# A change to a kernel

A Trainium2 kernel in Tile. Each change is traced through the code before it is run; then its result is given, and at the end why.

## The inputs

From the reference program:

~~~python
D_MODEL = 1024
BATCH = 1
SEQ = 128
DEPTH = 2
DEC_BATCH = 1
DEC_SEQ = 512
PAST_LEN = 128
GRID_W = 64
N_DIRS = 2
D_A = D_MODEL // 4
RW_HEAD = 64
H_A = D_A // RW_HEAD
LORA_W = 64
LORA_A = 64
LORA_G = 128
D_B = D_MODEL // 2
DIFF_DH = 64
H_B = D_B // (2 * DIFF_DH)
D_C = D_MODEL // 4
HY_ORDER = 2
HY_DIRS = 2
HY_BANDS = 16
HY_EMB = 1 + 2 * HY_BANDS
HY_FFN = 64
HY_TARGET = 1e-2
HY_SHORT_PCT = 0.3
HY_LONG_PCT = 1.5
D_FF = 4 * D_MODEL
ROPE_BASE = 10000.0
Q_BLOCK = 128
RMS_EPS = 1e-6
GN_EPS = 64e-5
COL_SIZES = (3 * D_A, 2 * LORA_W, 2 * LORA_A, LORA_G, D_B, D_B, D_B, 3 * D_C)
IN_COLS = sum(COL_SIZES)
kernel_name = 'hybrid_rwkv7_diffattn_hyena_dit_step'
_first_inputs = setup_inputs
_narrow_inputs = setup_inputs
~~~

The reference program's inputs, by name, type and shape:

~~~text
x_prompt: float32 [1, 128, 1024]
x_sample: float32 [1, 512, 1024]
state_rwkv: float32 [1, 2, 2, 4, 64, 64]
cache_k: float32 [1, 2, 128, 4, 2, 64]
cache_v: float32 [1, 2, 128, 4, 128]
c: float32 [1, 1024]
c_ctx: float32 [1024]
w_mod: float32 [2, 1024, 6144]
b_mod: float32 [2, 6144]
g_mix_pre: float32 [2, 1024]
g_mix_post: float32 [2, 1024]
g_ffn_pre: float32 [2, 1024]
g_ffn_post: float32 [2, 1024]
w_in: float32 [2, 1024, 3456]
rwkv_conv: float32 [2, 3, 768]
rwkv_w0: float32 [2, 2, 256]
rwkv_w2: float32 [2, 2, 64, 256]
rwkv_a0: float32 [2, 2, 256]
rwkv_a2: float32 [2, 2, 64, 256]
rwkv_g2: float32 [2, 128, 256]
rwkv_kk: float32 [2, 256]
rwkv_ka: float32 [2, 256]
rwkv_rk: float32 [2, 4, 64]
rwkv_ln_w: float32 [2, 256]
rwkv_ln_b: float32 [2, 256]
diff_lq1: float32 [2, 64]
diff_lk1: float32 [2, 64]
diff_lq2: float32 [2, 64]
diff_lk2: float32 [2, 64]
diff_subln: float32 [2, 128]
hy_conv_w: float32 [2, 3, 768]
hy_conv_b: float32 [2, 768]
hy_w1: float32 [2, 33, 64]
hy_b1: float32 [2, 64]
hy_freq: float32 [2, 64]
hy_w2: float32 [2, 64, 64]
hy_b2: float32 [2, 64]
hy_w3: float32 [2, 64, 1024]
hy_decay: float32 [2, 256]
hy_bias: float32 [2, 2, 256]
w_out: float32 [2, 1024, 1024]
w_ff1: float32 [2, 1024, 4096]
w_ff2: float32 [2, 4096, 1024]
~~~

## The kernel

This version passes the check below. Parts that the changes do not touch are left out, as marked.

~~~python
import math
from contextlib import ExitStack
import numpy as np
import concourse.bass as bass
import concourse.tile as tile
from concourse import mybir
F32 = mybir.dt.float32
F32R = mybir.dt.float32r
F16 = mybir.dt.float16
AF = mybir.ActivationFunctionType
ALU = mybir.AluOpType
AX = mybir.AxisListType
PSUM = bass.MemoryType.PSUM
P = 128
NL = 2
TL = 512
TC = 128
T = TL + TC
NT = T // P
D = 1024
KD = D // P
CW = math.exp(-0.5)
MAGIC = 1.5 * 2.0 ** 23
TWO_PI_HI = 6.28125
TWO_PI_LO = 2.0 * math.pi - 6.28125
V_GMP, V_GFP, V_RCONV, V_W0, V_A0, V_KK, V_KA, V_RK, V_LNW, V_LNB = 0, 8, 16, 34, 38, 42, 44, 46, 48, 50
V_HCONV, V_HCB, V_HBIAS, V_SUBLN, V_B1, V_FREQ, V_B2 = 52, 70, 76, 80, 81, 82, 83
NV = 84
def _round12(x):
    m, e = np.frexp(np.asarray(x, np.float64))
    return np.ldexp(np.rint(m * 4096.0) / 4096.0, e)
def _hl(c):
    h = _round12(c)
    return h.astype(np.float32), _round12(c - h).astype(np.float32)
def _consts():
# ... lines 36 to 59 left out
    cs = np.stack([np.tile(np.cos(ang), (2, 1)), np.tile(np.sin(ang) * sgn, (2, 1))], 1)
# ... lines 61 to 82 left out
    def pack(ms):
        out = []
        for m in ms:
            h, l = _hl(m)
            for q in (h, l):
                out.append(q.reshape(-1, P, q.shape[1]).transpose(1, 0, 2).reshape(P, -1))
        return np.ascontiguousarray(np.stack(out, 1).reshape(P, -1))
# ... lines 90 to 94 left out
class Net:
    def __init__(self, ctx, tc, I, O, dbg=None, nl=NL):
        self.ctx, self.tc, self.nc, self.I, self.O = ctx, tc, tc.nc, I, O
        self.dbg = dbg or {}
        self.nl = nl
        self.n = 0
        self.rr = self.nff = 0
    def psum(self, c, **kw):
        for nm, n in kw.items():
            self.n += 1
            setattr(self, nm, c.enter_context(self.tc.tile_pool(name=f"{nm}_{self.n}", bufs=n, space=PSUM,
                                                                reuse_waits="tile")))
    def sb(self, c, name, bufs, side=None):
        self.n += 1
        kw = {} if side is None else {"side": side}
        return c.enter_context(self.tc.tile_pool(name=f"{name}_{self.n}", bufs=bufs, reuse_waits="tile", **kw))
    def t(self, pool, shape, dt=F32, tag=None, nm=None, bufs=None):
        self.n += 1
        nm = nm or tag
        kw = {} if bufs is None else {"bufs": bufs}
        return pool.tile(shape, dt, name=f"{nm}_{self.n}", tag=tag, **kw)
    def split(self, h, l, src, he="v", le="v"):
        self.copy(he, h, src)
        eng = {"v": self.nc.vector, "g": self.nc.gpsimd}[le]
        eng.tensor_tensor(out=l, in0=src, in1=h.bitcast(F32), op=ALU.subtract)
    def copy(self, e, out, in_):
        if e == "a":
            self.nc.scalar.copy(out, in_)
        elif e == "v":
            self.nc.vector.tensor_copy(out, in_)
        else:
            self.nc.gpsimd.tensor_copy(out, in_)
    def pairA(self, dt, nm):
        x = self.t(self.pA, [P, 2, T], dt, "A", nm)
        return x[:, 0], x[:, 1]
    def pb2(self, nm="b2"):
        return self.t(self.b2, [P, 2, 512], F32, "b2", nm)
    def phz(self, nm="hz"):
        return self.t(self.hz, [P, 2, 512], F32, "hz", nm)
    def pb1(self, nm="b1"):
        return self.t(self.b1, [P, 512], F32, "b1", nm)
    def pc1(self, nm="c1"):
        return self.t(self.c1, [P, 512], F32, "c1", nm)
    def tr(self, out, in_):
        self.nc.tensor.transpose(out, in_, self.ident)
    def mm3(self, out, a, b, first, last):
        nc = self.nc
        nc.tensor.matmul(out, a[0], b[0], start=first, stop=False)
        nc.tensor.matmul(out, a[0], b[1], start=False, stop=False)
        nc.tensor.matmul(out, a[1], b[0], start=False, stop=last)
    def hl_tiles(self, pool):
        if pool is None:
            return self.t(self.pwh, [P, 1024], F32R, "wh"), self.t(self.pwl, [P, 1024], F32R, "wl")
        return tuple(self.t(pool, [P, 1024], F32R, tg) for tg in ("sh", "sl"))
    def load_w(self, src, pool=None):
        nc = self.nc
        r = self.t(self.pwr, [P, 1024], F32, "wr")
        nc.sync.dma_start(r, src)
        h, l = self.hl_tiles(pool)
        self.rr += 1
        self.split(h, l, r, he="a" if self.rr % 2 else "v", le="g" if self.rr % 3 == 0 else "v")
        return h, l
    def col(self, i, n=1, p0=0, p1=P):
        return self.vec[p0:p1, i:i + n]
    def setup(self):
        nc, tc, ctx, I = self.nc, self.tc, self.ctx, self.I
        ep = lambda *a, **k: ctx.enter_context(tc.tile_pool(*a, **k))
# ... lines 162 to 168 left out
        def cload(name, shape, dt=F32):
            x = self.t(pc, shape, dt, name)
            (nc.sync if dt == F32 else nc.gpsimd).dma_start(x, I["k_" + name])
            return x
# ... lines 173 to 196 left out
        nc, I = self.nc, self.I
# ... lines 198 to 222 left out
    def mod_bias(self, l, g, pool):
        bm = self.mt(pool, "mbias")
        self.nc.gpsimd.memset(bm, 0.0)
        for j in range(4):
            self.nc.sync.dma_start(bm[32 * j:32 * j + 2], self.I["bmod"][l, g, j])
        return bm
    def mod_group(self, l, g, pool, res, big=False):
        nc, I = self.nc, self.I
        bm = None
        ps = self.t(self.pm, [P, 512], F32, self.pmtag, "psmod")
# ... lines 233 to 259 left out
    def mt(self, pool, nm):
        return self.t(pool, [P, T], F32, "S", nm)[:, :512]
    def mod_cols(self, rows):
        ps = self.t(self.pm, [P, 512], F32, self.pmtag, "pscol")
        for q in range(4):
            self.tr(ps[:, q * P:(q + 1) * P], rows[:, q * P:(q + 1) * P])
        v = ps.rearrange("p (q j c) -> p j q c", q=4, j=4)
        return lambda j: lambda a: v[:, j + a, :, 0:2]
    def mod_scale(self, ps, gi, nm, vec):
        g = self.t(self.pl, [P, KD, 2], F32, nm)
        for a in range(2):
            gain = vec[:, gi + 4 * a:gi + 4 * a + 4].unsqueeze(2).to_broadcast([P, 4, 2])
            self.nc.vector.scalar_tensor_tensor(out=g[:, 4 * a:4 * a + 4], in0=ps(a), scalar=1.0, in1=gain,
                                                op0=ALU.add, op1=ALU.mult)
        return g
    def mod_shift(self, ps, nm):
        s = self.t(self.pl, [P, KD, 2], F32, nm)
        for a in range(2):
            self.nc.vector.tensor_copy(s[:, 4 * a:4 * a + 4], ps(a))
        return s
    def mod_rows(self, rows, js):
        d = self.t(self.pd, [2, 1024], F32, f"grow{self.n}")
        for a, j in enumerate(js):
            self.nc.sync.dma_start(d[:, a * 512:a * 512 + 512], rows[32 * j:32 * j + 2])
        return d
    def mod_gate(self, d, pool):
        out = []
        for c in range(2):
            g = self.t(pool, [P, 1024], F32, f"gate{c}", bufs=1)
            self.nc.sync.dma_start(g, d[c:c + 1].partition_broadcast(P))
            out.append(g.rearrange("p (a b) -> p a b", a=2))
        return out
    def mods(self, l, pool):
        rs = []
        yield from self.mod_group(l, 0, pool, rs)
        cols = self.mod_cols(rs[0])
        self.S1 = self.mod_shift(cols(0), "S1")
        self.G1 = self.mod_scale(cols(2), V_GMP, "G1", self.vecs[l])
        yield
    def mods_late(self, l, pool, out):
        rs = []
        yield from self.mod_group(l, 1, pool, rs, True)
        d1 = self.mod_rows(rs[0], (0, 1))
        S2 = self.mod_shift(self.mod_cols(rs[0])(2), "S2")
        yield
        yield from self.mod_group(l, 2, pool, rs, True)
        G2 = self.mod_scale(self.mod_cols(rs[1])(0), V_GFP, "G2", self.vecs[l])
        d2 = self.mod_rows(rs[1], (2, 3))
        out += [d1, S2, G2, d2]
        yield
    def rstd(self, pool, ss, n, eps, shape, nm="rstd"):
        r = self.t(pool, shape, F32, nm + "m")
        self.nc.gpsimd.tensor_scalar(out=r, in0=ss, scalar1=1.0 / n, scalar2=eps, op0=ALU.mult, op1=ALU.add)
        o = self.t(pool, shape, F32, nm)
        self.last_rstd = self.nc.gpsimd.tensor_tensor(
            out=o, in0=r, in1=self.mhalf[:shape[0]].to_broadcast(shape), op=ALU.pow).ins
        return o
    def denseA(self, src, act, apart=False):
        h, l = self.load_w(src)
        ps = self.pb2("psA")
        def mm(k, i, a, b, hf):
            self.nc.tensor.matmul(ps[:, hf, :320], (h, l)[a][:, k * P:(k + 1) * P],
                                  act[b][k][:, hf * 320:hf * 320 + 320],
                                  start=k == 0 and i == 0, stop=k == KD - 1 and i == 2)
# ... lines 324 to 334 left out
        return ps[:, :, :320]
    def denseB(self, pss, srcs, act, order=None, need=None):
        n = len(srcs)
        order = order or range(n)
        for q, i in enumerate(order):
            for k in (2 * i, 2 * i + 1) if need else ():
                need(k)
            w = self.load_w(srcs[i])
            for j in range(NT):
                self.pairs(pss[j], w, act, i, j, q == 0, q == n - 1)
    def pairs(self, ps, w, act, i, j, first, last):
        for kk in range(2):
            k = 2 * i + kk
            a = (act[0][k][:, j * P:(j + 1) * P], act[1][k][:, j * P:(j + 1) * P])
            b = (w[0][:, kk * 512:kk * 512 + 512], w[1][:, kk * 512:kk * 512 + 512])
            self.mm3(ps, a, b, first and kk == 0, last and kk == 1)
    def five(self):
        return [self.pc1("psB") for _ in range(NT)]
    def dense_apart(self, ws, act):
        n = len(ws)
        for j in range(NT):
            ps = self.pc1("psD")
            for i in range(n):
                self.pairs(ps, ws[i], act, i, j, i == 0, i == n - 1)
            yield j, ps
    def ff_load(self, sa, px):
        w = {"raw": self.t(self.pwr, [P, 1024], F32, "wr", "ffa")}
        self.nc.sync.dma_start(w["raw"], sa)
        self.ff_split(w, w["raw"], ("B11", "B21"), px)
        return w
    def ff_split(self, w, x, nm, px):
        h, l = self.hl_tiles(None if self.nff % 2 else px)
        self.nff += 1
        self.split(h, l, x, "a", "v")
        for i, n in enumerate(nm):
            w[n] = (h[:, i * 512:i * 512 + 512], l[:, i * 512:i * 512 + 512])
    def ff_load_rest(self, w, sb, px):
# ... lines 372 to 375 left out
        t4 = self.t(px, [P, 512], F32, "x4r", bufs=1)
        lo, hi = slice(0, 512), slice(512, 1024)
        sub = lambda o, x, y: nc.gpsimd.tensor_tensor(out=o, in0=x, in1=y, op=ALU.subtract)
        sub(t[:, hi], b[:, hi], b[:, lo])
# ... lines 380 to 387 left out
    def ff_prod(self, w, a):
        ps = self.pc1("psF")[:, :320]
        for i in range(4):
            self.mm3(ps, [x[:, i * P:i * P + P] for x in w], a[i], i == 0, i == 3)
        return ps
# ... lines 393 to 410 left out
    def ff_square(self, r, out):
        for i, (h, l) in enumerate(out):
            x = r[:, i].rearrange("p a t -> p (a t)")
            self.nc.vector.scalar_tensor_tensor(out=x, in0=x, scalar=0.0, in1=x, op0=ALU.max, op1=ALU.mult)
            self.split(h, l, x, "a", "v")
    def ff_pair(self, w, A, tmp, out):
# ... lines 417 to 419 left out
        add = lambda o, a, b, e=nc.vector, op=ALU.add: e.tensor_tensor(out=o, in0=a, in1=b, op=op)
        nc.scalar.copy(c12, self.ff_prod(w["B11"], A["A11"]))
        add(c11, c12, self.ff_prod(w["B21"], A["A12"]))
        nc.scalar.copy(c22, self.ff_prod(w["T1"], A["S1"]))
        add(c12, c12, self.ff_prod(w["T2"], A["S2"]))
        add(c21, c12, self.ff_prod(w["T3"], A["S3"]))
# ... lines 426 to 430 left out
    def ff_first(self, ys):
        A = {"A11": [], "A12": []}
        for y in ys:
            x = self.t(self.pA, [P, 2, 2, 320], F32R, "A", "ffA")
            self.split(x[:, 0], x[:, 1], y[:, :, :320], "a", "v")
            for b in range(2):
                A[("A11", "A12")[b]].append((x[:, 0, b], x[:, 1, b]))
        return A
    def ff_rest(self, ys, A, pool, tmp):
# ... lines 440 to 446 left out
        for i, y in enumerate(ys):
            if i % 2 == 0:
                t0 = tl(tmp, "f")
            x, t2 = t0[:, :, i % 2], tl(pool, "Ax")
            t2s.append(t2)
            self.split(x[:, 0], x[:, 1], y[:, 0, 320:], "a", "v")
            self.split(t2[:, 0, 0], t2[:, 1, 0], y[:, 1, 320:], "a", "v")
            A["A21"].append((x[:, 0], x[:, 1]))
            A["A22"].append((t2[:, 0, 0], t2[:, 1, 0]))
        for i, y in enumerate(ys):
            t1, t2 = tl(self.pA, "A"), t2s[i]
# ... lines 458 to 468 left out
            for n, x, q in (("S1", t1, 0), ("S2", t1, 1), ("S3", t2, 1), ("S4", t3, i % 2)):
                A[n].append((x[:, 0, q], x[:, 1, q]))
    def conv(self, u, w0, step, out, bias=None):
        nc = self.nc
        wm, wc, wp = (self.col(w0 + j * step) for j in range(3))
        if bias is None:
            nc.scalar.activation(out, u, AF.Copy, scale=wc)
        else:
            nc.scalar.activation(out, u, AF.Identity, scale=wc, bias=bias)
        for a, b in ((0, TL), (TL, T)):
            nc.vector.scalar_tensor_tensor(out=out[:, a + 1:b], in0=u[:, a:b - 1], scalar=wm, in1=out[:, a + 1:b],
                                           op0=ALU.mult, op1=ALU.add)
            nc.vector.scalar_tensor_tensor(out=out[:, a:b - 1], in0=u[:, a + 1:b], scalar=wp, in1=out[:, a:b - 1],
                                           op0=ALU.mult, op1=ALU.add)
    def h2(self, x):
        return x.rearrange("p (h n) -> p h n", h=2)
    def mm640(self, lhsT, rhs, parts=P):
        ps = self.phz("ps640")
        pairs = lhsT if isinstance(lhsT, list) else [(lhsT, rhs)]
        for hf in range(2):
            for i, (a, b) in enumerate(pairs):
                self.nc.tensor.matmul(ps[:parts, hf, :320], a, b[:, hf * 320:hf * 320 + 320],
                                      start=i == 0, stop=i == len(pairs) - 1)
        return ps[:parts, :, :320]
    def headscale(self, pool, sq, n, eps, fn):
        nc = self.nc
        ps = self.pb1("pshs")
        for j in range(NT):
            nc.tensor.matmul(ps[:, 2 * j:2 * j + 2], sq[:, j * P:(j + 1) * P], self.hsum, start=True, stop=True)
        m = self.t(pool, [P, 2 * NT], F32, "hsm")
        nc.vector.tensor_scalar(out=m, in0=ps[:, :2 * NT], scalar1=1.0 / n, scalar2=eps, op0=ALU.mult, op1=ALU.add)
        r = self.t(pool, [P, 2 * NT], F32, "hsr")
        nc.gpsimd.tensor_tensor(out=r, in0=m, in1=self.mhalf.to_broadcast([P, 2 * NT]), op=ALU.pow)
        rb = sq
        nc.vector.tensor_copy(rb.rearrange("p (j f) -> p j f", f=64), r.unsqueeze(2).to_broadcast([P, 2 * NT, 64]))
        yield
        for a, b in ((0, 384), (384, T)):
            ps = self.pb1("pshb")
            for j in range(a, b, P):
                self.tr(ps[:, j - a:j - a + P], rb[:, j:j + P])
            fn(slice(a, b), ps[:, :b - a])
            yield
    def attention(self, l, pool, head, fill, back):
        units = []
        stages = (self.at_scores, self.at_values, self.at_out)
        todo = [(h, j) for h in range(4) for j in range(NT)]
        nxt = head
        for n in range(len(todo) + 2):
            if n < len(todo):
                h, j = todo[n]
                if j == 0:
                    head = nxt
                    self.at_v(l, h, head)
                    head["yb"] = self.t(pool, [P, T], F32, "yb", bufs=1)
                if j == 2 and h < 3:
                    nxt = self.at_head(l, h + 1)
                units.append({"j": j, "h": h, "head": head})
            for k, f in enumerate(stages):
                if 0 <= n - k < len(todo):
                    f(units[n - k], pool)
            for _ in range(2):
                next(back, None)
            if n >= 16:
                next(fill, None)
        for _ in back:
            pass
        for _ in fill:
            pass
    def at_tile(self, nm):
        return self.t(self.pA, [P, 2, T], F32, "A", nm)
    def at_head(self, l, h):
        nc, I = self.nc, self.I
        rot = [(i + 16) % 32 for i in range(32)]
        kr = self.at_tile("kr").rearrange("p a t -> p (a t)")
        vq = self.at_tile("vq").rearrange("p a t -> p (a t)")
        nc.sync.dma_start(kr[:, TL:T], I["cache_kT"][l, h])
        nc.sync.dma_start(kr[:, T:T + TC], self.Qd[4 + h][:, TL:])
        nc.sync.dma_start(kr[:, T + TC:T + 2 * TC], self.Qd[h][:, TL:])
        q = vq[:, 768:]
        for isq in range(2):
            u, sh = (self.t(self.pS, [P, T], F32, "S", nm)[:, :TL] for nm in ("ql", "rsh"))
            nc.sync.dma_start(u, self.Qd[h if isq else 4 + h][:, :TL])
            nc.vector.stream_shuffle(sh, u, rot)
            nc.gpsimd.tensor_tensor(out=sh, in0=sh, in1=self.rope[:, 1], op=ALU.mult)
            nc.vector.tensor_tensor(out=u, in0=u, in1=self.rope[:, 0], op=ALU.mult)
            nc.vector.tensor_tensor(out=q if isq else kr[:, :TL], in0=u, in1=sh, op=ALU.add)
        return {"kr": kr, "vq": vq}
    def at_v(self, l, h, head):
        vt = head["vq"][:, :(NT + 1) * P].rearrange("p (j t) -> p j t", t=P)
        hs = slice(h * P, (h + 1) * P)
        self.nc.sync.dma_start(vt[:, :NT], self.Vd[:, :, hs])
        self.nc.sync.dma_start(vt[:, NT], self.I["cache_v"][l][:, hs])
        head["vt"] = vt
    def at_scores(self, u, pool):
        nc, H, j = self.nc, u["head"], u["j"]
        lat = j < 4
        nk = u["nk"] = T if lat else TC
        pm = []
        s = self.t(pool, [P, 2], F32, "asum")
        q = H["vq"][:, 768 + j * P:768 + (j + 1) * P] if lat else H["kr"][:, T + TC:T + 2 * TC]
        pss = [self.t(self.pss, [P, 1024], F32, "pss") for _ in range(2)]
        for a, b, o in ((0, TL, 0), (TL, T, TL)) if lat else ((T, T + TC, 0),):
            for m in range(2):
                r = slice(64 * m, 64 * m + 64)
                nc.tensor.matmul(pss[m][:, o:o + b - a], q[r], H["kr"][r, a:b], start=True, stop=True)
        for m in range(2):
            ps = pss[m]
            mn = self.t(pool, [P, 1], F32, "amin")
            nc.vector.tensor_reduce(out=mn, in_=ps[:, :nk], axis=AX.X, op=ALU.min)
            pe = self.t((self.pwh, self.pwl)[m], [P, 1024], F32, ("wh", "wl")[m], "pexp")[:, :T]
            nc.scalar.activation(pe[:, :nk], ps[:, :nk], AF.Exp, bias=mn, scale=-1.0, accum_out=s[:, m:m + 1])
            pm.append(pe)
        rc = self.t(pool, [P, 1], F32, "arec")
        nc.vector.reciprocal(rc, s[:, 1:2])
        cf = self.t(pool, [P, 1], F32, "acf")
        nc.vector.scalar_tensor_tensor(out=cf, in0=s[:, 0:1], scalar=rc, in1=self.nlam, op0=ALU.mult, op1=ALU.mult)
        e0 = u["e0"] = self.t(pool, [P, 1], F32, "ae0", bufs=4)
        nc.gpsimd.tensor_tensor(out=e0, in0=s[:, 0:1], in1=s[:, 0:1], op=ALU.mult)
        w = u["w"] = pm[0]
        nc.vector.scalar_tensor_tensor(out=w[:, :nk], in0=pm[1][:, :nk], scalar=cf, in1=w[:, :nk],
                                       op0=ALU.mult, op1=ALU.add)
    def at_values(self, u, pool):
        nc, w, nk, j = self.nc, u["w"], u["nk"], u["j"]
        wt = self.t(self.pwr, [P, 1024], F32, "wr", "awt")[:, :T]
        for i0 in range(0, nk, TL):
            w_ = min(TL, nk - i0)
            pst = self.pb1("pst")
            for i in range(w_ // P):
                self.tr(pst[:, i * P:(i + 1) * P], w[:, i0 + i * P:i0 + (i + 1) * P])
            self.copy("a" if i0 or j % 2 else "v", wt[:, i0:i0 + w_], pst[:, :w_])
        pso = self.t(self.pso, [P, 512], F32, "pso")[:, :P]
        for i in range(nk // P):
            v = u["head"]["vt"][:, (i if i < 4 else NT) if j < 4 else 4]
            nc.tensor.matmul(pso, wt[:, i * P:(i + 1) * P], v, start=i == 0, stop=i == nk // P - 1)
        o = u["o"] = self.t(pool, [P, P], F32, "ao")
        nc.scalar.copy(o, pso)
    def at_out(self, u, pool):
        nc, o, j, yb = self.nc, u["o"], u["j"], u["head"]["yb"]
        on = self.t(pool, [P, P], F32, "aon")
        ss = self.t(pool, [P, 1], F32, "ass")
        nc.scalar.activation(on, o, AF.Square, accum_out=ss)
        sm = self.t(pool, [P, 1], F32, "asm")
        nc.gpsimd.tensor_scalar(out=sm, in0=u["e0"], scalar1=128e-6, scalar2=ss, op0=ALU.mult, op1=ALU.add)
        r = self.t(pool, [P, 1], F32, "ars")
        nc.gpsimd.tensor_tensor(out=r, in0=sm, in1=self.mhalf, op=ALU.pow)
        nc.gpsimd.tensor_scalar(out=on, in0=o, scalar1=r, scalar2=None, op0=ALU.mult)
        psy = self.pb1("psy")[:, :P]
        self.tr(psy, on)
        nc.scalar.activation(yb[:, j * P:(j + 1) * P], psy, AF.Copy, scale=self.slw)
        if j == NT - 1:
            nc.sync.dma_start(self.Yd[2 + u["h"]], yb)
    def emit_mix(self, pool, mix, k):
        if k < 2:
            x = self.rw[k]["mix"]
            mix[0][k], mix[1][k] = x[:, 0], x[:, 1]
            return
        y = self.t(self.pwr, [P, 1024], F32, "wr", "ym")[:, :T]
        self.nc.sync.dma_start(y, self.Yd[k])
        x = self.t(pool, [P, 2, T], F32R, "M", bufs=6)
        self.split(x[:, 0], x[:, 1], y, "a", "g" if k % 3 == 2 else "v")
        mix[0][k], mix[1][k] = x[:, 0], x[:, 1]
        if "mix" in self.dbg:
            self.nc.sync.dma_start(self.dbg["mix"][k], y)
    @staticmethod
    def weave(*gens, back=None):
        gens = list(gens)
        while gens:
            for g in list(gens):
                try:
                    next(g)
                except StopIteration:
                    gens.remove(g)
            if back is not None:
                next(back, None)
    @staticmethod
    def mesh(*gens):
        gens = list(gens)
        while gens:
            for g in list(gens):
                try:
                    next(g)
                    yield
                except StopIteration:
                    gens.remove(g)
    @staticmethod
    def chain(*gens):
        for g in gens:
            yield from g
    def rw_operands(self, l, ur, pool, tmp):
        nc, I = self.nc, self.I
# ... lines 659 to 674 left out
        S = lambda nm: self.t(ptmp, [P, T], F32, "S", nm)
        self.rw = [{"ug": ug, "g2": g2} for _ in range(2)]
        def pair(nm):
            self.npair += 1
            if self.npair > 10:
                return self.t(self.pA, [P, 2, T], F32, "A", nm)
            return self.t(self.pA2, [P, 2, T], F32, "A2", nm)
        def start(p):
            w = self.rw[p]
            r, k, v = (ur[2 * i + p] for i in range(3))
            s = S("ksq")
            nc.scalar.activation(s, k, AF.Square, scale=self.col(V_KK + p))
            kk = S("kk")
            vt = self.t(pk, [P, T], F32, "vt")
            w.update(r=r, k=k, v=v, kk=kk, kds=self.t(pk, [P, T], F32, "bon"),
                     vt=vt.rearrange("p (j t) -> p j t", j=NT), s=[None] * 2, done=set())
            yield from self.headscale(psm, s, 0.25, 4e-12, lambda sl, bc: nc.vector.scalar_tensor_tensor(
                out=kk[:, sl], in0=k[:, sl], scalar=self.col(V_KK + p), in1=bc, op0=ALU.mult, op1=ALU.mult))
            yield from self.tokmajor(vt, v)
        def prep(p):
            return [self.rw_prep(l, p, d, self.rw[p], uw, ua, w2, a2, smask, S, pair, prw, psm) for d in range(2)]
        def tail(p):
            w = self.rw[p]
            toks = [pair("tok") for _ in range(2)]
            for d, tok in enumerate(toks):
                w["s"][d]["tok"] = tok.rearrange("p q (j t) -> p q j t", j=NT)
                for q in range(2):
                    yield from self.tokmajor(tok[:, q], w["s"][d]["BK"][:, q].rearrange("p j t -> p (j t)"))
            kds = w["bon"] = w["kds"]
            nc.vector.scalar_tensor_tensor(out=kds, in0=w["r"], scalar=self.col(V_RK + p), in1=kds,
                                           op0=ALU.mult, op1=ALU.mult)
            yield from self.each640([(self.bones, kds)], lambda sl, ps: nc.vector.tensor_tensor(
                out=kds[:, sl], in0=w["v"][:, sl], in1=ps, op=ALU.mult))
# ... lines 708 to 711 left out
    def rw_begin(self, pool, pG):
        nc = self.nc
        self.bp = [self.t(pool, [P, 2, 2, P], F32, f"bp{i}", bufs=1) for i in range(2)]
        for x in self.bp:
            nc.gpsimd.memset(x, 0.0)
        self.nbp = self.ng = 0
        def groups(p):
            ss = self.rw[p]["s"]
            g = [{"ent": [(ss[d], j) for j in ss[d]["order"][a:a + 2]]} for a in (0, 2) for d in range(2)]
            return g + [{"ent": [(ss[0], 4), (ss[1], 4)]}]
        self.gs = [groups(0), groups(1)]
        self.inv = [self.rw_inverse(G, pG, pool, i) for i, G in enumerate(self.gs[0] + self.gs[1])]
        for g in self.inv[:2]:
            for _ in range(2):
                next(g)
                yield
    def rw_scan(self, l, pool, pG, fin, back):
        nc = self.nc
        def one_dir(p, Gs, d):
            for G, idx in ((Gs[d], (0, 1)), (Gs[2 + d], (0, 1)), (Gs[4], (d,))):
                while "tf" not in G:
                    yield
                yield from self.rw_states(l, p, G, idx, w_[p]["vt"], w_[p]["y5"], w_[p]["done"], pool)
            ready[p] += 1
        def finish_when(p):
            while ready[p] < 2:
                yield
            yield from finish(p)
        def inv_at(g, tick):
            for _ in range(tick):
                yield
            yield from g
        def finish(p):
# ... lines 745 to 759 left out
            if "mix" in self.dbg:
                nc.sync.dma_start(self.dbg["mix"][p], yc)
        w_, ready = self.rw, [0, 0]
        for p in range(2):
            w_[p]["yacc"] = self.t(self.pS, [P, T], F32, "S", "yacc")
            w_[p]["y5"] = w_[p]["yacc"].rearrange("p (j t) -> p j t", j=NT)
        gs = self.gs
        actors = [one_dir(p, gs[p], d) for p in range(2) for d in range(2)]
        actors += [inv_at(g, max(4 * i - 2, 0)) for i, g in enumerate(self.inv)]
        self.weave(*actors, finish_when(0), finish_when(1), back=back)
        for _ in back:
            pass
    def each640(self, pairs, fn):
        for hf in range(2):
            sl = slice(hf * 320, hf * 320 + 320)
            ps = self.pb1("ps640")[:, :320]
            for i, (a, b) in enumerate(pairs):
                self.nc.tensor.matmul(ps, a, b[:, sl], start=i == 0, stop=i == len(pairs) - 1)
            fn(sl, ps)
            yield
    def rw_prep(self, l, p, d, w, tw, ua, w2, a2, smask, S, pair, pool, psm):
        nc, I = self.nc, self.I
        r, k, kk, kds = w["r"], w["k"], w["kk"], w["kds"]
        fs = slice(p * P, (p + 1) * P)
        v5 = lambda x: x.rearrange("p (j t) -> p j t", j=NT)
        ds_ = slice(64 * d, 64 * d + 64)
        sw, aa = S("sw"), S("aa")
        nc.scalar.activation(self.h2(sw), self.mm640(w2[ds_, fs], tw[ds_]), AF.Tanh, scale=0.5,
# ... lines 788 to 793 left out
        L = S("L")
# ... lines 795 to 808 left out
        ZR = pair("ZR")
        Z, R = ZR[:, 0], ZR[:, 1]
# ... lines 811 to 819 left out
        BK = pair("BK")
# ... lines 821 to 841 left out
        w["s"][d] = {"d": d, "order": order, "ZR": q4(ZR), "Z": v5(Z), "R": v5(R), "BK": q4(BK), "st": st, "cur": 0,
                "pmid": pmid, "pend": pend}
    def tokmajor(self, out, src):
        for a, b in ((0, 384), (384, T)):
            ps = self.pb1("pstr")
            for j in range(a, b, P):
                self.tr(ps[:, j - a:j - a + P], src[:, j:j + P])
            self.nc.scalar.copy(out[:, a:b], ps[:, :b - a])
            yield
    def bank4(self, pool, tag):
        return self.t(pool, [P, 512], F32, tag).rearrange("p (u t) -> p u t", u=4)
    def rw_inverse(self, G, pG, pool, ci):
# ... lines 854 to 880 left out
        H = lambda nm, bufs, dt=F16: self.t(pG, [P, 4, P], dt, nm, bufs=bufs)
# ... lines 882 to 890 left out
        ps = self.bank4(self.px, "px")
# ... lines 892 to 915 left out
        ps = self.bank4(self.px, "px")
# ... lines 917 to 920 left out
        ps = self.bank4(self.px, "px")
# ... lines 922 to 926 left out
    def rw_states(self, l, p, G, idx, vt, yacc, done, pool):
        nc, O = self.nc, self.O
        gb, gk, tf = G["gb"], G["gk"], G["tf"]
        for i in idx:
# ... lines 931 to 941 left out
            X = self.t(pool, [P, P], F32, "sX")
# ... lines 943 to 947 left out
            SA = self.t(pool, [P, P], F32, "sA")
# ... lines 949 to 985 left out
    def sinp(self, pool, out, x, shape):
        nc = self.nc
        q = self.t(pool, shape, F32, "hs", "hq")
        nc.vector.tensor_scalar(out=q, in0=x, scalar1=1.0 / (2.0 * math.pi), scalar2=MAGIC, op0=ALU.mult, op1=ALU.add)
        nc.vector.tensor_scalar(out=q, in0=q, scalar1=-MAGIC, scalar2=None, op0=ALU.add)
        nc.vector.scalar_tensor_tensor(out=x, in0=q, scalar=-TWO_PI_HI, in1=x, op0=ALU.mult, op1=ALU.add)
        nc.vector.scalar_tensor_tensor(out=x, in0=q, scalar=-TWO_PI_LO, in1=x, op0=ALU.mult, op1=ALU.add)
        nc.vector.tensor_scalar(out=x, in0=x, scalar1=3.14159250, scalar2=-3.14159250, op0=ALU.min, op1=ALU.max)
        nc.scalar.activation(out, x, AF.Sin)
    def filter_loads(self, tp, setup, between):
        nc, I = self.nc, self.I
# ... lines 997 to 1040 left out
    def filter_spectra(self, l, f, tp):
# ... lines 1042 to 1044 left out
        for o in range(2):
# ... lines 1046 to 1072 left out
            for cs, op in enumerate((ALU.add, ALU.subtract)):
# ... lines 1074 to 1081 left out
                F = self.t(tp, [P, 2, 512], F32, "hF", bufs=1)
# ... lines 1083 to 1104 left out
        nc.gpsimd.tensor_scalar(out=nrm[:, 4:], in0=nrm[:, 4:], scalar1=1.0 / 128, scalar2=None, op0=ALU.mult)
    def cload(self, pool, shape, src, tag, bufs):
        x = self.t(pool, shape, F32R, tag, bufs=bufs)
        self.nc.gpsimd.dma_start(x, src)
        return x
    def hyena_consts(self, pool):
        f = [self.cload(pool, [P, 1024], self.I["k_dftf"][:, i * 1024:(i + 1) * 1024], f"dftf{i}", 1) for i in range(4)]
        f = [x.rearrange("p (q k c) -> p q k c", q=2, k=2) for x in f]
        self.dftf = {(par, cs): f[2 * par + cs] for par in range(2) for cs in range(2)}
        c = self.cload(pool, [P, 1024], self.I["k_dftc"], "dftc", 1)
        self.dftc = c.rearrange("p (s q c) -> p s q c", s=4, q=2)
    def dft_piece(self, pool, src, par, cs):
        i = par * 2 + cs
        x = self.cload(pool, [P, 1024], self.I[src][:, i * 1024:(i + 1) * 1024], "dft", 4)
        return x.rearrange("p (q k c) -> p q k c", q=2, k=2)
    def long_conv(self, l, o, z, gate, pool, last=False):
        nc = self.nc
        nrm = self.nrm[l]
        H = lambda dt, nm: self.t(pool, [P, 512], dt, "H", nm, bufs=13)
        c2 = lambda x: x.rearrange("p (a c) -> p a c", c=256)
        F = []
# ... lines 1126 to 1145 left out
        Z = []
# ... lines 1147 to 1163 left out
        ps = self.pb1("psz")
# ... lines 1165 to 1168 left out
        def cmul(zr, zi, fr, fi, w):
            t1, t2, t3 = (c2(H(F32, "cm"))[:, :w] for _ in range(3))
            nc.vector.tensor_tensor(out=t1, in0=zr, in1=fr, op=ALU.mult)
            nc.gpsimd.tensor_tensor(out=t2, in0=zi, in1=fi, op=ALU.mult)
            nc.vector.tensor_tensor(out=t1, in0=t1, in1=t2, op=ALU.subtract)
            nc.vector.tensor_tensor(out=t3, in0=zr, in1=fi, op=ALU.mult)
            nc.gpsimd.tensor_tensor(out=zi, in0=zi, in1=fr, op=ALU.mult)
            nc.vector.tensor_tensor(out=t3, in0=t3, in1=zi, op=ALU.add)
            return t1, t3
# ... lines 1178 to 1189 left out
        cf = []
# ... lines 1191 to 1196 left out
        for ct in range(2):
            cs_ = slice(ct * P, (ct + 1) * P)
            ps = c2(self.pb1("psz"))
            for par in range(2):
                for cs in range(2):
                    h, lo = fold[par, cs]
                    m = im[par, cs]
                    for ft_ in range(2):
                        self.mm3(ps[:, par], (h[:, ft_, cs_], lo[:, ft_, cs_]), (m[:, 0, ft_], m[:, 1, ft_]),
                                 cs == 0 and ft_ == 0, cs == 1 and ft_ == 1)
            pc_ = self.pb1("psz")
            for cs in range(2):
                self.mm3(pc_[:, :TC], (cf[cs][0][:, cs_], cf[cs][1][:, cs_]),
                         (self.dftc[:, 2 + cs, 0], self.dftc[:, 2 + cs, 1]), cs == 0, cs == 1)
            cv = self.t(pool, [P, T], F32, "hz", bufs=3)
            nc.scalar.activation(cv, z[ct], AF.Copy, scale=self.col(V_HBIAS + 2 * o + ct))
            cc = o * 2 + ct
            cl = cv[:, :TL].rearrange("p (t r) -> p r t", r=2)
            nc.vector.scalar_tensor_tensor(out=cl, in0=ps, scalar=nrm[:, cc:cc + 1], in1=cl, op0=ALU.mult, op1=ALU.add)
            nc.vector.scalar_tensor_tensor(out=cv[:, TL:], in0=pc_[:, :TC], scalar=nrm[:, 4 + cc:5 + cc],
                                           in1=cv[:, TL:], op0=ALU.mult, op1=ALU.add)
            y = cv
            nc.vector.tensor_tensor(out=y, in0=gate[ct], in1=cv, op=ALU.mult)
            outs.append(y)
        return outs
    def hyena(self, l, x, pool):
        c = self.cload(pool, [P, 1024], self.I["k_dftc"], "dftc", 1)
        self.dftc = c.rearrange("p (s q c) -> p s q c", s=4, q=2)
        z1 = self.long_conv(l, 0, x[4:6], x[0:2], pool)
        z2 = self.long_conv(l, 1, z1, x[2:4], pool, True)
        for ct in range(2):
            self.nc.sync.dma_start(self.Yd[6 + ct], z2[ct])
    def postnorm(self, halves, x, gate, pool):
        nc = self.nc
        ss = self.t(pool, [P, 2], F32, "pss")
        ts = [self.t(pool, [P, 512], F32, "ptmp") for _ in range(2)]
        for i in range(2):
# ... lines 1234 to 1241 left out
    def norm_tok(self, x, out, pool, junk=None):
        nc = self.nc
        ss = self.t(pool, [P, 1], F32, "ss")
        nc.scalar.activation(out if junk is None else junk, x, AF.Square, accum_out=ss)
        r = self.rstd(pool, ss, D, 1e-6, [P, 1])
        nc.vector.tensor_scalar(out=out, in0=x, scalar1=r, scalar2=None, op0=ALU.mult)
    def act_tiles(self):
        x = [self.t(self.pA, [P, 2, T], F32R, "A", f"act{k}") for k in range(KD)]
        return [y[:, 0] for y in x], [y[:, 1] for y in x]
    def norm_raw(self, xn, j0, j1, G, S, ys):
        nc = self.nc
        a, b = j0 * P, j1 * P
        for i in range(4):
            for q in range(2):
                k = i + 4 * q
                y = ys[i][:, q]
                ps = self.pb1("pstr")
                for j in range(j0, j1):
                    self.tr(ps[:, j * P - a:j * P - a + P], xn[j][:, k * P:(k + 1) * P])
                c = int(j0 == 4)
                if c and q or not c and i % 2:
                    nc.vector.tensor_scalar(out=y[:, a:b], in0=ps[:, :b - a], scalar1=G[:, k, c:c + 1],
                                            scalar2=S[:, k, c:c + 1], op0=ALU.mult, op1=ALU.add)
# ... lines 1265 to 1267 left out
    def norm_feat(self, xn, j0, j1, G, S, act, pool, two=False):
# ... lines 1269 to 1271 left out
        for k in range(KD):
            ps = self.pb2("pstr")[:, 0] if two else self.pb1("pstr")
            for j in range(j0, j1):
                self.tr(ps[:, j * P - a:j * P - a + P], xn[j][:, k * P:(k + 1) * P])
            y = self.t(pool, [P, 384], F32, "hT") if two else self.t(pool, [P, 2, T], F32, "ym", "hT")[:, 0]
            m = min(b, TL) - a
            nc.scalar.activation(y[:, :m], ps[:, :m], AF.Identity, scale=G[:, k, 0:1], bias=S[:, k, 0:1])
            if b > TL:
                nc.vector.tensor_scalar(out=y[:, m:w], in0=ps[:, m:w], scalar1=G[:, k, 1:2], scalar2=S[:, k, 1:2],
                                        op0=ALU.mult, op1=ALU.add)
            self.split(act[0][k][:, a:b], act[1][k][:, a:b], y[:, :w], "a" if k % 2 else "v", "g" if k % 4 == 0 else "v")
    def prologue(self, xsrc, setup):
        nc = self.nc
        with ExitStack() as c:
            self.psum(c, b2=2, hz=1)
            ph = self.sb(c, "hf", 2, "right")
            pn = self.sb(c, "n", 2)
            px = self.sb(c, "nx", 5)
            self.pm, self.pmtag = self.b2, "b2"
            mods = self.mods(0, pn)
            nets = self.filter_loads(ph, setup, mods)
# ... lines 1293 to 1297 left out
            for j in range(NT):
                x = self.t(px, [P, D], F32, "xl")
                nc.sync.dma_start(x, xsrc[j])
                self.norm_tok(x, x, pn, self.t(px, [P, D], F16, "xj", bufs=1))
                xn.append(x)
                if j == 2:
                    with self.tc.issue_after(self.last_rstd):
# ... lines 1305 to 1315 left out
    def column(self, l, i, act, out, apart=False, scale=1.0):
        ps = self.denseA(self.I["w_in"][l, i], act, apart)
        self.nc.scalar.activation(self.h2(out), ps, AF.Copy, scale=scale)
        if "u" in self.dbg:
            self.nc.sync.dma_start(self.dbg["u"][i], out)
    def hyena_rwkv_columns(self, l, act, pR, ph, stack):
        hx = []
        for i in range(6):
# ... lines 1324 to 1326 left out
            self.conv(u, V_HCONV + i, 6, x, bias=self.col(V_HCB + i))
            hx.append(x)
        self.hyena(l, hx, self.sb(stack, "hy", 1))
        ur = [None] * 9
# ... lines 1331 to 1340 left out
    def qkv_columns(self, l, act, pv):
        nc, I, O = self.nc, self.I, self.O
        for h in range(4):
            for i in (4 + h, h):
                u = self.t(self.pS, [P, T], F32, "S")
                self.column(l, i, act, u, scale=-0.125 if i < 4 else 1.0)
                nc.sync.dma_start(self.Qd[i], u)
                if i >= 4:
                    nc.sync.dma_start(O["ck"][l, i - 4], u[:, TL:])
        self.rope = self.t(self.pS, [P, 2, TL], F32, "rope", bufs=1)
        nc.sync.dma_start(self.rope, I["k_rope"].rearrange("p (a b) -> p a b", a=2))
        head = self.at_head(l, 0)
        x, y = self.pb2("psB"), self.pb2("psB")
        pss = [x[:, 0], x[:, 1], y[:, 0], y[:, 1], self.phz("psB1")[:, 0]]
        self.denseB(pss, [I["w_v"][l, i] for i in range(4)], act)
        for j in range(NT):
            v = self.t(pv, [P, T], F32, "S", "vs")[:, :512]
            self.copy("v" if j % 2 else "a", v, pss[j])
            nc.sync.dma_start(self.Vd[:, j], v)
            if j == 4:
                nc.sync.dma_start(O["cv"][l], v)
        return head
    def layer(self, l, act, xsrc, xdst):
        nc, tc, I, O = self.nc, self.tc, self.I, self.O
        self.vec = self.vecs[l]
        last = l == self.nl - 1
        self.nlam, self.slw, self.omka, self.hb, self.hka = self.sm[l]
        dram = lambda nm, shape: self.t(self.pd, shape, F32, f"{nm}{l}")
        self.Yd = [dram(f"mix{i}_", [P, T]) for i in range(KD)]
        self.Qd = [dram(f"qk{i}_", [P, T]) for i in range(8)]
        x1d = dram("x1_", [NT, P, D])
        self.Vd = dram("v_", [P, NT, 512])
        late = []
        cR, c = ExitStack(), ExitStack()
        self.pS = self.sb(c, "q", 4, "right")
        pR = self.sb(cR, "ur", 9, "right")
        with ExitStack() as c1:
            self.psum(c1, b2=2, hz=1)
            with ExitStack() as ch:
                ur = self.hyena_rwkv_columns(l, act, pR, self.sb(ch, "hx", 1), ch)
            self.pA2 = self.sb(c, "ra", 10)
            prw = self.sb(c, "rw", 2)
            pk = self.sb(c, "rk", 2)
            ptmp, psm = self.sb(cR, "rt", 7, "right"), self.sb(cR, "rv", 2, "right")
            for _ in self.rw_operands(l, ur, (pk, prw), (ptmp, psm)):
                pass
            head0 = self.qkv_columns(l, act, ptmp)
        cR.close()
        prs, prg = self.sb(c, "rs", 2, "right"), self.sb(c, "rg", 2, "right")
        with ExitStack() as ca:
            self.psum(ca, pss=2, pm=1, pso=1)
            self.pmtag = "pm"
            self.attention(l, self.sb(ca, "at", 2), head0, self.rw_begin(prs, prg), self.mods_late(l, self.pS, late))
        with c:
            self.psum(c, px=3, pq=2, pm=1)
            self.pmtag = "pm"
            self.rw_scan(l, prs, prg, self.sb(c, "rf", 1), iter(()) if last else self.mods(l + 1, self.pS))
        d1, S2, G2, d2 = late
        with ExitStack() as c0:
            self.psum(c0, c1=6)
            pacc = self.sb(c0, "acc", 1, "right")
            acc = [self.t(pacc, [P, D], F32, f"acc{j}") for j in range(NT)]
            pm = self.sb(c0, "nm", 2, "right")
            pwx = self.sb(c0, "wx", 2, "right")
            with ExitStack() as c:
                pM = self.sb(c, "M", 1)
                pw = self.sb(c, "w4", 2)
                px = self.sb(c, "x", 3)
                gate = self.mod_gate(d1, px)
                mix = [[None] * KD, [None] * KD]
                pss = self.five()
                self.denseB(pss, [I["w_out"][l, 0, i] for i in range(4)], mix, (1, 2, 3, 0),
                            lambda k: self.emit_mix(pM, mix, k))
                for j in range(NT):
                    self.copy("a", acc[j][:, :512], pss[j])
                ws = [self.load_w(I["w_out"][l, 1, i], pw if i < 2 else None) for i in range(4)]
                for j, ps in self.dense_apart(ws, mix):
                    x = self.t(px, [P, D], F32, "x")
                    nc.sync.dma_start(x, xsrc[j])
                    self.postnorm([acc[j][:, :512], ps], x, gate[j == 4], pm)
                    nc.sync.dma_start(x1d[j], x)
                    if "x1" in self.dbg:
                        nc.sync.dma_start(self.dbg["x1"][j], x)
                    self.norm_tok(x, acc[j], pm)
                    if j == 2:
                        ys = [self.t(self.pA, [P, 2, T], F32, "A", "yr") if i < 2 else
                              self.t(pm, [P, 2, T], F32, "ym", "yr") for i in range(4)]
                        self.norm_raw(acc, 0, 3, G2, S2, ys)
                        A = self.ff_first(ys)
            last_norm = self.last_rstd
# ... lines 1431 to 1436 left out
            for ch in range(4):
# ... lines 1438 to 1449 left out
                for p in range(len(f), 4):
                    f.append(fresh())
                    q = 4 * ch + p
                    w = self.ff_load(wsrc(q)[0], pwx)
# ... lines 1454 to 1456 left out
                    else:
                        self.ff_load_rest(w, wsrc(q)[1], pwx)
                    self.ff_pair(w, A, pm, parts(f[p]))
                fs = [x for y in f for x in y]
                fh, fl = [x[:, 0] for x in fs], [x[:, 1] for x in fs]
# ... lines 1462 to 1465 left out
                for hf in range(2):
                    src = [I["w_ff2"][l, ch, hf, i] for i in range(4)]
                    hs = slice(hf * 512, hf * 512 + 512)
                    if ch < 3 or hf == 0:
                        pss = self.five()
                        self.denseB(pss, src, (fh, fl))
                        for j in range(NT):
                            if ch == 0:
                                self.copy("a", acc[j][:, hs], pss[j])
                            else:
                                nc.vector.tensor_tensor(out=acc[j][:, hs], in0=pss[j], in1=acc[j][:, hs], op=ALU.add)
            if not last:
                act = self.act_tiles()
            ws = [self.load_w(x, pwx if i < 2 else px) for i, x in enumerate(src)]
            for j, ps in self.dense_apart(ws, (fh, fl)):
                x = self.t(px, [P, D], F32, "x")
                nc.sync.dma_start(x, x1d[j])
                a = acc[j][:, 512:]
                nc.vector.tensor_tensor(out=a, in0=ps, in1=a, op=ALU.add)
                self.postnorm([acc[j][:, :512], a], x, gate[j == 4], pm)
                nc.sync.dma_start(xdst[j], x)
                if not last:
                    self.norm_tok(x, acc[j], pm)
                    if j == 2:
                        self.norm_feat(acc, 0, 3, self.G1, self.S1, act, pm)
            if not last:
                self.norm_feat(acc, 3, 5, self.G1, self.S1, act, pm)
        return act
    def run(self):
        setup = self.setup()
        next(setup)
        x0 = self.I["x"]
        xs = [x0] + [self.t(self.pd, [NT, P, D], F32, f"x2_{l}") for l in range(self.nl - 1)] + [self.O["y"]]
        self.Fd = [self.t(self.pd, [2, 2, P, 1280], F32, f"spec{l}") for l in range(self.nl)]
        act = self.prologue(x0, setup)
        for l in range(self.nl):
            act = self.layer(l, act, xs[l], xs[l + 1])
_COLS_A = list(range(1152, 2176)) + list(range(0, 1152)) + list(range(2688, 3456))
def _arrays(inp):
    A = np.ascontiguousarray
# ... lines 1506 to 1521 left out
    def cols(x):
        return x.reshape(NL, -1, P).transpose(0, 2, 1)
    def pad(x):
        return np.concatenate([x, np.zeros_like(x)], 1)[:, :, None]
# ... lines 1526 to 1545 left out
_OUTS = {"y": (NT, P, D), "stT": (NL, 2, 2, P, 64), "ck": (NL, 4, P, P), "cv": (NL, P, 512)}
def _results(o):
    y = o["y"].reshape(T, D)
    st = o["stT"].reshape(NL, 2, 4, 64, 64).transpose(0, 1, 2, 4, 3)[None]
    ck = o["ck"].reshape(NL, 4, 2, 64, P).transpose(0, 4, 1, 2, 3)[None]
    cv = o["cv"].reshape(NL, P, 4, P)[None]
    A = np.ascontiguousarray
    return A(y[None, TL:]), A(y[None, :TL]), A(st), A(ck), A(cv)
def kernel(**inputs):
    import concourse.bacc as bacc
    from concourse.bass_utils import run_bass_kernel_spmd
    arrays = _arrays(inputs)
    nc = bacc.Bacc("TRN2", target_bir_lowering=False, num_devices=1)
    I = {k: nc.dram_tensor(f"in_{k}_dram", v.shape, mybir.dt.from_np(v.dtype), kind="ExternalInput").ap()
         for k, v in arrays.items()}
    O = {k: nc.dram_tensor(f"out_{k}_dram", s, F32, kind="ExternalOutput").ap() for k, s in _OUTS.items()}
    with tile.TileContext(nc, schedule_with_timeline_sim=True) as tc, ExitStack() as ctx:
        Net(ctx, tc, I, O).run()
    r = run_bass_kernel_spmd(nc, [{f"in_{k}_dram": v for k, v in arrays.items()}], core_ids=[0])
    return _results({k: r.results[0][f"out_{k}_dram"] for k in _OUTS})
~~~

## The check

Each version is built for the chip and then run in the instruction-level simulator with its race detector on. The run must end, and the outputs must be finite and agree with the reference within bounds. A version can fail by a data race, a semaphore race, a deadlock, NaN or inf, wrong values, a read of memory that it has not written, or a refusal by the build. The simulator fills memory that was never written with NaN and refuses most reads of bytes that still belong to an earlier tile. Tile gives a tile its slot at its first write; tiles of one tag take their slots in the order in which the code first writes them, while other ready work may be reordered; a deadlock over slots is found when the kernel is built. The race detector takes semaphore waits and drains, with what follows from them, as order. Queue order serves between TensorE's matmuls and transposes, except in the row-tile case below; on another engine it does not order a compute instruction's write after an earlier compute instruction's read, whatever the distance. It also counts as data races, when nothing orders them, two engines on one PSUM bank and 32-partition quadrant, reads included; two matmuls from different row tiles of one tiling mode into one bank and quadrant; and two Pool instructions in which different Q7 cores both read or both write the same 16 partitions, the cores being counted from each operand's start partition. A wait on an engine's compute instruction covers its earlier compute instructions. Most reads of SBUF or PSUM bytes last written under another tensor's name are refused, padding included.

## Change 1, to the kernel above

~~~diff
--- before.py
+++ after.py
@@ -538,7 +538,6 @@
         return self.t(self.pA, [P, 2, T], F32, "A", nm)
     def at_head(self, l, h):
         nc, I = self.nc, self.I
-        rot = [(i + 16) % 32 for i in range(32)]
         kr = self.at_tile("kr").rearrange("p a t -> p (a t)")
         vq = self.at_tile("vq").rearrange("p a t -> p (a t)")
         nc.sync.dma_start(kr[:, TL:T], I["cache_kT"][l, h])
@@ -547,8 +546,10 @@
         q = vq[:, 768:]
         for isq in range(2):
             u, sh = (self.t(self.pS, [P, T], F32, "S", nm)[:, :TL] for nm in ("ql", "rsh"))
-            nc.sync.dma_start(u, self.Qd[h if isq else 4 + h][:, :TL])
-            nc.vector.stream_shuffle(sh, u, rot)
+            src = self.Qd[h if isq else 4 + h][:, :TL]
+            nc.sync.dma_start(u, src)
+            for b in range(0, P, 16):
+                nc.sync.dma_start(sh[b:b + 16], src[b ^ 16:(b ^ 16) + 16])
             nc.gpsimd.tensor_tensor(out=sh, in0=sh, in1=self.rope[:, 1], op=ALU.mult)
             nc.vector.tensor_tensor(out=u, in0=u, in1=self.rope[:, 0], op=ALU.mult)
             nc.vector.tensor_tensor(out=q if isq else kr[:, :TL], in0=u, in1=sh, op=ALU.add)
@@ -567,9 +568,9 @@
         s = self.t(pool, [P, 2], F32, "asum")
         q = H["vq"][:, 768 + j * P:768 + (j + 1) * P] if lat else H["kr"][:, T + TC:T + 2 * TC]
         pss = [self.t(self.pss, [P, 1024], F32, "pss") for _ in range(2)]
-        for a, b, o in ((0, TL, 0), (TL, T, TL)) if lat else ((T, T + TC, 0),):
-            for m in range(2):
-                r = slice(64 * m, 64 * m + 64)
+        for m in range(2):
+            r = slice(64 * m, 64 * m + 64)
+            for a, b, o in ((0, TL, 0), (TL, T, TL)) if lat else ((T, T + TC, 0),):
                 nc.tensor.matmul(pss[m][:, o:o + b - a], q[r], H["kr"][r, a:b], start=True, stop=True)
         for m in range(2):
             ps = pss[m]
@@ -578,9 +579,9 @@
             pe = self.t((self.pwh, self.pwl)[m], [P, 1024], F32, ("wh", "wl")[m], "pexp")[:, :T]
             nc.scalar.activation(pe[:, :nk], ps[:, :nk], AF.Exp, bias=mn, scale=-1.0, accum_out=s[:, m:m + 1])
             pm.append(pe)
+        cf = self.t(pool, [P, 1], F32, "acf")
         rc = self.t(pool, [P, 1], F32, "arec")
         nc.vector.reciprocal(rc, s[:, 1:2])
-        cf = self.t(pool, [P, 1], F32, "acf")
         nc.vector.scalar_tensor_tensor(out=cf, in0=s[:, 0:1], scalar=rc, in1=self.nlam, op0=ALU.mult, op1=ALU.mult)
         e0 = u["e0"] = self.t(pool, [P, 1], F32, "ae0", bufs=4)
         nc.gpsimd.tensor_tensor(out=e0, in0=s[:, 0:1], in1=s[:, 0:1], op=ALU.mult)
~~~

### Trace

1. The diff by hunk.
 - Hunk 1 removes the list `rot` from `at_head`.
 - Hunk 2 names `src = self.Qd[...][:, :TL]` (DRAM, [128, 512]), loads `u` from it, and replaces `nc.vector.stream_shuffle(sh, u, rot)` by eight sync DMAs of 16 partitions into `sh`. The buffers are two `pS` tiles of tag "S" and a `Qd` tensor.
 - Hunk 3 swaps the two loops around the score matmul, so `m` is outer and the column pieces inner. It touches `pss[0]` and `pss[1]`, each [128, 1024] F32 in PSUM, with `start=True, stop=True` throughout.
 - Hunk 4 moves the `cf` tile() call (tag "acf") ahead of `rc` (tag "arec").

2. The removed `rot`. It is local to `at_head`, and its only printed user there was the shuffle. No later line of `at_head` names it, so no NameError follows.

3. Does the new index give the same permutation? The old list has `rot[i] = (i + 16) % 32` within each block of 32 partitions, so output 0 takes input 16, output 15 takes 31, output 16 takes 0 and output 31 takes 15. New trips: b = 0 reads rows 16:32 into 0:16; b = 16 reads 0:16 into 16:32; b = 64 reads 80:96; b = 112 has 112 ^ 16 = 96 and reads 96:112 into 112:128. The XOR flips bit 4 only, so every block of 32 swaps halves, in either direction of the shuffle's convention, since the permutation is its own inverse. All upper bounds are at most 128. The data are the same float32 bits that `u` receives. Values agree.

4. Are all bytes of `sh` written before `tensor_tensor(out=sh, in0=sh, in1=self.rope[:, 1])` reads them? The ranges 0:16, 16:32, ..., 112:128 cover all 128 partitions, and each row is 512 elements, matching `[:, :TL]`. The remaining 128 columns of the [P, T] tile are read by nobody here. The Pool multiply must wait for eight DMAs, not one DVE instruction. Every access is through a `pool.tile()` view, so each write is a recorded dependency and each DMA completion is waited for in full. The printed code already has a tile filled by several DMAs before one consumer: `mod_bias` loads four strips of `bm`, and `kr` receives three loads plus a DVE write.

5. Is the source in DRAM landed when the eight DMAs read it? `qkv_columns` writes `self.Qd[i]` by `nc.sync.dma_start(self.Qd[i], u)`, and all eight `i` precede `at_head(l, 0)` in code order; later heads come later still. The Trainium skill states that two DMAs through one engine or queue are not ordered and that a dependent one needs the first's completion semaphore. `Qd` entries come from `self.pd` via `dram`, so they are tiles with tracked read-after-write, and the kept `u` load reads the same range under the same tracking. The eight reads are each inside that written range. Nothing rewrites `Qd` in the layer's printed lines after that; the next layer takes tiles named with its own `l`. This suspicion has no path to a race.

6. Is each DMA legal? The destination is 16 partitions taken from dim 0, with a contiguous 2048-byte run per row; the source rows have a pitch of 640 × 4 bytes. Float32 to float32 means no cast, so SP is a permitted issuer. Both slowest dims are 16, so sixteen engines take one row each, far below 65,535 descriptors. The start partitions 16 and 48 are not multiples of 32, but the quadrant rules concern engines, and the DMA side addresses any partition. `sh` is already a slice when `sh[b:b + 16]` is taken, a form also used by `q[r]` on a sliced `q`. Legal.

7. What waits go with the removed shuffle? It read `u` and wrote `sh` on DVE. Its read of `u` had to finish before the in-place DVE `u * rope`; with the reader gone, that ordering is no longer needed, because the shuffled data now come from DRAM. The in-place multiply still depends on the `u` load. The final DVE add reads `u` from DVE and `sh` from Pool, each tracked. The Pool instruction reads and writes the same partitions from start 0, so each Q7 core stays on its own 16 partitions.

8. Could slots of tag "S" deadlock? `pS` has four slots. First writes per trip remain `ql`, then `rsh`, in code order; two trips give ql, rsh, ql, rsh, as before. `mods_late` draws "S" tiles from the same pool, and `mod_group` is partly left out, but its calls relative to `at_head` are untouched and `at_head` holds the same number of tiles for the same consumers. What changes is that the sync queue, not DVE, carries the wait for `rsh`'s slot. That slot's earlier tile is freed here by consumers preceding it in code. In the first call, these are the column tiles, whose readers are the `Qd` and `ck` stores, issued on sync before these loads. On the second trip, the slots come from earlier "S" tiles in the same way. No printed instruction needed to free a slot is placed behind the new DMAs.

9. Does the loop swap break the row-tile rule? `m = 0` uses `q[0:64]` and `m = 1` uses `q[64:128]`: different row tiles. Each `pss` tile is 4096 bytes, two banks, and two slots make four banks. New lat order: pss[0] columns 0:512 (first bank), pss[0] 512:640 (second bank), pss[1] 0:512, pss[1] 512:640. The rows-0 tile writes only pss[0], the rows-64 tile only pss[1], so no bank receives both while they are live. For j = 4 there is one piece, (640, 768, 0), per `m`, in two different banks.

10. Across units the question is whether a slot could change hands between row tiles. A new `pss` tile may take a slot only after the earlier tile's `tensor_reduce` and Exp have finished; these in turn waited for that tile's matmuls. Even an exchange of slots would therefore be ordered by semaphore, not queue order alone.

11. Accumulation bits: every matmul has `start=True` and owns its bank for that write; 0:512 fills one bank exactly and 512:640 lies in the next. Clearing one bank's bits cannot affect finished data in another. The reduction over `ps[:, :nk]` reads 640 or 128 written columns, with no unwritten read. It may now begin on pss[0] while the PE writes pss[1], which is in other banks, so no collision.

12. `cf` before `rc`: the tags differ, and a slot is taken at first write, which is still reciprocal to `rc`, then the fused op to `cf`. Only the numbers in the names swap; they stay unique.

13. Space: no pool, `bufs` or shape changed.

14. Weighing: the riskiest new access is the set of eight direct reads of `Qd` into partial partitions of `sh`, closed by `src` being a view of a tracked DRAM tile and by the XOR ranges covering 0 to 127. The residual doubt is the sync queue's slot waits beside the unseen lines of `mod_group`. No step reached a failure, so the forecast is a pass.

Verdict before the run: it passes the check (chance of passing: 90 in 100).

### Result

The version passed the check. It also gave the right result on a Trainium2 chip.

## Why change 1 passed

A near version failed with a data race:

~~~text
PsumBankConflict: PSUM bank conflict (core 0): PE WRITE(pss_811_3774) and the earlier PE WRITE(pss_811_3774) both use PSUM bank 1, partitions 0-31, and nothing orders them: the earlier instruction is PE instruction #1916 and engine PE is only synchronized with PE instructions through #1914. PSUM collision: two Tensor Engine matmuls from different row tiles (stationary operands at SBUF partitions 64 and 0, tiling mode 64x128) write the same PSUM bank quadrant (partitions 0-127 and 0-127) without ordering. The PE array runs different row tiles of one tiling mode concurrently; on trn2 this is NRT error 1004 (PSUM_COLLISION) at 4 or more fp32 columns per matmul and silently wrong sums at 1-2 col [cut]
~~~

From that version to this one (the hunks that bear on the fault; 4 others are left out):

~~~diff
--- before.py
+++ after.py
@@ -514,5 +514,4 @@
         todo = [(h, j) for h in range(4) for j in range(NT)]
         nxt = head
-        self.scores = self.t(self.pss, [P, 2560], F32, "pss")
         for n in range(len(todo) + 2):
             if n < len(todo):
@@ -524,5 +523,5 @@
                 if j == 2 and h < 3:
                     nxt = self.at_head(l, h + 1)
-                units.append({"n": n, "j": j, "h": h, "head": head, "ps": self.scores[:, 1280 * (n % 2):1280 * (n % 2) + 1280]})
+                units.append({"j": j, "h": h, "head": head})
             for k, f in enumerate(stages):
                 if 0 <= n - k < len(todo):
@@ -568,11 +568,8 @@
         s = self.t(pool, [P, 2], F32, "asum")
         q = H["vq"][:, 768 + j * P:768 + (j + 1) * P] if lat else H["kr"][:, T + TC:T + 2 * TC]
-        pss = [u["ps"][:, T * m:T * m + T] for m in range(2)]
-        for i in range(2 if lat else 1):
-            for m in range(2):
-                r = slice(64 * m, 64 * m + 64)
-                c = (TL, 3 * P)[m] if u["n"] % 2 == 0 else (2 * P, P)[m]
-                a, b = ((0, c), (c, T))[i] if lat else (T, T + TC)
-                o = a if lat else 0
+        pss = [self.t(self.pss, [P, 1024], F32, "pss") for _ in range(2)]
+        for m in range(2):
+            r = slice(64 * m, 64 * m + 64)
+            for a, b, o in ((0, TL, 0), (TL, T, TL)) if lat else ((T, T + TC, 0),):
                 nc.tensor.matmul(pss[m][:, o:o + b - a], q[r], H["kr"][r, a:b], start=True, stop=True)
         for m in range(2):
@@ -1391,5 +1390,5 @@
         prs, prg = self.sb(c, "rs", 2, "right"), self.sb(c, "rg", 2, "right")
         with ExitStack() as ca:
-            self.psum(ca, pss=1, pm=1)
+            self.psum(ca, pss=2, pm=1, pso=1)
             self.pmtag = "pm"
             self.attention(l, self.sb(ca, "at", 2), head0, self.rw_begin(prs, prg), self.mods_late(l, self.pS, late))
~~~

The likeliest break is at the score matmuls. `r = slice(64 * m, 64 * m + 64)` makes m = 0 and m = 1 different row tiles, and by the PSUM rule in the Trainium skill, which the message repeats, two row tiles of one tiling mode may not write one bank and quadrant unordered.

`pss = [self.t(self.pss, [P, 1024], F32, "pss") for _ in range(2)]` keeps this right. 1024 fp32 columns are 4096 bytes, two whole banks, so each row tile has its own banks whichever loop is outer. The change reorders the loops around this line but leaves the line alone.

The near version shared one [P, 2560] tile, five banks. In an even unit m = 0 held columns 0:640 and m = 1 held 640:1280. Piece 640:1024 from rows 64 and piece 512:640 from rows 0 then both fall in 512:1024, the tile's second bank. Odd units share 1536:2048 in the same way. The message reports bank 1, one `pss` tensor and operands at partitions 64 and 0. The pair is likely the even one, if the tile starts at bank 0. Queue order does not serve between row tiles of one tiling mode that write one bank and quadrant.

The new DMAs are closed by the XOR ranges covering partitions 0 to 127 and by `sh` and `Qd` being tracked tiles.

The trace in hindsight. Step 9 decided the case: two `pss` tiles of 4096 bytes each, four banks in all, with the rows-0 tile writing only `pss[0]` and the rows-64 tile only `pss[1]`. Step 10 closed slot reuse through the readers' waits. Step 14 ranked the `Qd` reads as riskiest; the near run puts the sharper risk at the row tiles, which step 9 had already closed. Step 8 rests partly on left-out lines of `mod_group`: its first-call account recounts correctly, four column tiles for four slots, while later calls could not be traced fully. The pass settles that slot doubt for the build, and the chip run gave the right result.

To carry over. When matmuls whose operands start at different partitions (0 and 64) are reordered or repacked, compute each output's 512-column PSUM bank and check that no bank and quadrant takes writes from both row tiles of one tiling mode without a wait or an explicit drain between them.
